# A change to a kernel

A Trainium2 kernel in raw Bass. Each change is traced through the code before it is run; then its result is given, and at the end why.

## The inputs

From the reference program:

~~~python
D_MODEL = 2048
BATCH = 1
SEQ = 512
DEPTH = 1
CHUNK = 64
Q_BLOCK = 128
HEAD_DIM = 128
N_HEADS = D_MODEL // HEAD_DIM
A_HEADS = N_HEADS // 4
A_SUB = HEAD_DIM // 2
B_HEADS = N_HEADS // 2
B_KV_HEADS = B_HEADS // 4
WINDOW = 128
W_CHUNKS = WINDOW // CHUNK
C_HEADS = N_HEADS - A_HEADS - B_HEADS
IDX_HEADS = 8
IDX_DIM = 64
TOPK_MAX = 256
NUM_BUCKETS = 32
MAX_DISTANCE = 128
D_FF = 5632
CONV_W = 3
EPS = 1e-6
A_Q = A_HEADS * 2 * A_SUB
A_V = A_HEADS * HEAD_DIM
B_Q = B_HEADS * HEAD_DIM
B_KV = B_KV_HEADS * HEAD_DIM
C_Q = C_HEADS * HEAD_DIM
C_KV = HEAD_DIM
C_IQ = IDX_HEADS * IDX_DIM
IN_SIZES = (A_Q, A_Q, A_V, B_Q, B_KV, B_KV, C_Q, C_KV, C_KV, C_IQ, IDX_DIM, IDX_HEADS)
SPLIT_POINTS = tuple(int(s) for s in np.cumsum(IN_SIZES)[:-1])
D_IN = int(sum(IN_SIZES))
kernel_name = 'hybrid_parallel_heads_chunk_causal_encoder'
_drawn_inputs = setup_inputs
def setup_inputs(seed: int = 0) -> dict:
    key = jax.random.key(seed)
    ks = jax.random.split(key, 24)
    def nrm(k, shape, s):
        return jax.random.normal(k, shape, jnp.float32) * s
    def gain(k, shape):
        return 1.0 + 0.05 * jax.random.normal(k, shape, jnp.float32)
    return {
        'x': nrm(ks[0], (BATCH, SEQ, D_MODEL), 1.0),
        'rel_bias': nrm(ks[1], (NUM_BUCKETS, N_HEADS), 0.3),
        'norm1_g': gain(ks[2], (DEPTH, D_MODEL)),
        'w_in': nrm(ks[3], (DEPTH, D_MODEL, D_IN), D_MODEL ** -0.5),
        'a_q_norm': gain(ks[4], (DEPTH, A_SUB)),
        'a_k_norm': gain(ks[5], (DEPTH, A_SUB)),
        'a_lambda_q1': nrm(ks[6], (DEPTH, A_SUB), 0.1),
        'a_lambda_k1': nrm(ks[7], (DEPTH, A_SUB), 0.1),
        'a_lambda_q2': nrm(ks[8], (DEPTH, A_SUB), 0.1),
        'a_lambda_k2': nrm(ks[9], (DEPTH, A_SUB), 0.1),
        'a_subln': gain(ks[10], (DEPTH, HEAD_DIM)),
        'b_q_norm': gain(ks[11], (DEPTH, HEAD_DIM)),
        'b_k_norm': gain(ks[12], (DEPTH, HEAD_DIM)),
        'b_sinks': nrm(ks[13], (DEPTH, B_HEADS), 0.5),
        'c_q_norm': gain(ks[14], (DEPTH, HEAD_DIM)),
        'c_k_norm': gain(ks[15], (DEPTH, HEAD_DIM)),
        'w_out': nrm(ks[16], (DEPTH, D_MODEL, D_MODEL), D_MODEL ** -0.5),
        'norm2_g': gain(ks[17], (DEPTH, D_MODEL)),
        'w_up': nrm(ks[18], (DEPTH, D_MODEL, 2 * D_FF), D_MODEL ** -0.5),
        'conv_w': nrm(ks[19], (DEPTH, CONV_W, D_FF), CONV_W ** -0.5),
        'conv_b': nrm(ks[20], (DEPTH, D_FF), 0.02),
        'w_down': nrm(ks[21], (DEPTH, D_FF, D_MODEL), D_FF ** -0.5),
    }
def setup_inputs(seed=0):
    import zlib
    import numpy as np
    out = dict(_drawn_inputs(seed))
    spreads = {}
    factors = {'a_q_norm': 2.92,
     'a_lambda_q1': 157.688,
     'a_lambda_k2': 135.146,
     'b_q_norm': 8.0,
     'b_k_norm': 8.0,
     'b_sinks': 8.0,
     'c_q_norm': 8.0,
     'c_k_norm': 8.0,
     'conv_b': 5.46,
     'a_subln': 3.111,
     'a_lambda_k1': 5.055}
    for name, (base, spread) in spreads.items():
        noise = np.random.default_rng([zlib.crc32(name.encode()), seed]).standard_normal(out[name].shape)
        drawn = base * np.exp(spread * noise) if base else spread * noise
        out[name] = __import__('jax').numpy.asarray(drawn.astype(out[name].dtype))
    for name, factor in factors.items():
        out[name] = (out[name] * factor).astype(out[name].dtype)
    return out
~~~

## The kernel

This version passes the check below. Parts that the changes do not touch are left out, as marked.

~~~python
import math
import numpy as np
import concourse.bass as bass
from concourse import mybir
F32 = mybir.dt.float32
F32R = mybir.dt.float32r
ALU = mybir.AluOpType
ACT = mybir.ActivationFunctionType
AX = mybir.AxisListType
P = 128
SEQ, D = 512, 2048
CHUNK = 64
HD = 128
A_HEADS, B_HEADS, B_KV, C_HEADS = 4, 8, 2, 4
A_SUB = HD // 2
IDX_HEADS, IDX_DIM = 8, 64
TOPK = 128
BUCKETS = 32
D_FF = 5632
EPS = 1e-6
LAM_INIT = 0.8 - 0.6 * math.exp(0.0)
HIDDEN = -1e30
TAKEN = -(2.0 ** 127)
TT = SEQ // P
KT = D // P
BLK = 512
HEADS = D // HD
SUPER = D_FF // BLK
FT = D_FF // P
AQ, AK, AV = 0, 512, 1024
BQ, BK = 1536, 2560
CQ, CK, IQ, IK = 3072, 3584, 3840, 4352
D_IN = 4424
W_IN_BLOCKS = [
# ... lines 35 to 44 left out
NORMS = {"ckv": (1, 128), "cq": (4, 128), "aq": (8, 64), "ak": (8, 64), "bkv": (2, 128), "bq0": (4, 128), "bq1": (4, 128)}
G1, G2, PA_Q, PA_K, PB_Q, PB_K, PC_Q, PC_K, PA_SUB, N_PARAMS = 0, 16, 32, 33, 34, 35, 36, 37, 38, 39
PIECES = {
# ... lines 48 to 57 left out
V_OF = {"a": 0, "b": 512, "c": 768}
V_COLS = 896
RING = 4
AHEAD = RING - 1
IN_PAIRS = 8 * len(W_IN_BLOCKS)
OUT_AT = IN_PAIRS
MLP_AT = OUT_AT + 8 * (D // BLK)
S_RING, PT_RING = 4, 3
OUT_ORDER = [12, 14, 4, 6, 8, 10, 0, 2]
BIAS_SPAN = 640
def bucket_one_hot():
    rel = np.arange(BIAS_SPAN) - (SEQ - 1)
    half, exact = BUCKETS // 2, BUCKETS // 4
    n = np.abs(rel)
    ratio = np.log(np.maximum(n, 1).astype(np.float32) / np.float32(exact)) / np.float32(math.log(128 / exact))
    large = np.minimum(exact + (ratio * np.float32(half - exact)).astype(np.int32), half - 1)
    bucket = (rel > 0) * half + np.where(n < exact, n, large)
    return (bucket[None, :] == np.arange(BUCKETS)[:, None]).astype(np.float32)
class Tally:
    def __init__(self, sem):
        self.sem, self.base, self.n = sem, 0, 0
    def up(self, instruction):
        instruction.then_inc(self.sem, 1)
        self.n += 1
    def now(self):
        return self.base + self.n
    def enter(self, i, per_turn):
        self.start, self.per_turn = self.base + self.n, per_turn
        self.base, self.n = self.start + i * per_turn, 0
    def leave(self, turns):
        assert self.n == self.per_turn, (self.n, self.per_turn)
        self.base, self.n = self.start + turns * self.per_turn, 0
HEAD_ORDER = [*range(12, 16), *range(4, 12), *range(0, 4)]
def attention_items():
    return [(f, i) for f in HEAD_ORDER for i in range(TT)]
def group_of(f):
    return "a" if f < 4 else "b" if f < 12 else "c"
def keys_of(f, i):
    return (max(i - 1, 0), min(i, 1) + 1) if group_of(f) == "b" else (0, i + 1)
def attention_slot(s):
    items, steps = attention_items(), []
    if 2 <= s < len(items) + 2:
        steps.append(("turn", s - 2))
    if s < len(items):
        steps.append(("scores", s))
        if s % TT == 1 and 1 < s // TT + 1 < HEADS:
            steps.append(("bias", s // TT + 1))
    if 1 <= s <= len(items):
        steps.append(("soft", s - 1))
    if 3 <= s < len(items) + 3:
        steps.append(("values", s - 3))
        f, i = items[s - 3]
        if i == TT - 1:
            steps.append(("head_out", f))
            if f < A_HEADS:
                steps.append(("head_norm", f))
    for lag, stage in ((1, "head_root"), (2, "head_scale")):
        if 0 <= s - 3 - lag < len(items):
            f, i = items[s - 3 - lag]
            if i == TT - 1 and f < A_HEADS:
                steps.append((stage, f))
    return steps
def steps_of_projections_and_attention():
    beside = [[] for _ in range(OUT_AT + 8)]
    for b, (name, _) in enumerate(W_IN_BLOCKS):
        if name in NORMS:
            beside[8 * b + 8].append(("norm", b))
            beside[8 * b + 10].append(("norm_scale", b))
        for j in range(len(PIECES[name])):
            beside[8 * b + 11 + j // 2].append(("piece", b, j))
    indexer = [("index", i, h) for i in range(1, TT) for h in range(IDX_HEADS)]
    for n, step in enumerate(indexer):
        beside[20 + n // 6].append(step)
    beside[24] += [("bias", 0), ("bias", 1)]
    for i, (first, per_pair) in {1: (21, 4), 2: (25, 3.2), 3: (30, 3)}.items():
        for r in range(TOPK // 8):
            beside[first + int(r / per_pair)].append(("topk", i, r))
    slots = [34 + n * 14 // 16 for n in range(16)] + [48 + n // 2 for n in range(32)]
    slots += [70 + n // 3 for n in range(16)] + [OUT_AT + 4, OUT_AT + 4, OUT_AT + 5, OUT_AT + 5, OUT_AT + 5]
    for s, p in enumerate(slots):
        beside[p] += attention_slot(s)
    steps = [("params",)]
    for p in range(AHEAD):
        steps += [("x_tile", 2 * p), ("x_tile", 2 * p + 1), ("split", p)]
    for p in range(AHEAD, 8):
        beside[p - AHEAD] += [("x_tile", 2 * p), ("x_tile", 2 * p + 1)]
    beside[4] += [("x_squares",), ("bias_rows",)]
    for p in range(IN_PAIRS):
        steps += [("split", p + AHEAD), ("mm", p // 8, p % 8)]
        if p % 8 == 7:
            steps.append(("evac", p // 8))
        steps += beside[p]
    for j in range(8):
        if j < 6:
            steps += [("split_o", OUT_ORDER[j]), ("split_o", OUT_ORDER[j] + 1)]
        steps += [("split", OUT_AT + j + AHEAD), ("out_mm", j), *beside[OUT_AT + j]]
        if j == 5:
            steps += [("split_o", f) for f in range(A_HEADS)]
    steps.append(("out_evac",))
    return steps
def bank_uses(steps):
    uses, former, total, at = {}, [None] * 8, 0, 0
    banks = [4, 5, 6]
    for s in steps:
        need = {"params": 2, "bias_rows": 2, "x_tile": 1, "piece": 1, "index": 1, "turn": 1, "head_norm": 1}.get(s[0], 0)
        if s[0] == "scores":
            need = 2 if group_of(attention_items()[s[1]][0]) == "a" else 1
        for part in range(need):
            b = banks[at % len(banks)]
            uses.setdefault(s, []).append((b, former[b], total))
            former[b] = (s, part)
            total += 1
            at += 1
    return uses, former, total
def trunk_kernel(nc, x, rel_bias, norm1_g, w_in, a_q_norm, a_k_norm, a_lambda_q1, a_lambda_k1, a_lambda_q2, a_lambda_k2, a_subln, b_q_norm, b_k_norm,
                 b_sinks, c_q_norm, c_k_norm, w_out, norm2_g, w_up, conv_w, conv_b, w_down, one_hot, out):
    steps = steps_of_projections_and_attention()
    uses, last_use, shared_total = bank_uses(steps)
    items = attention_items()
    soft_no, count = [], 0
# ... lines 178 to 184 left out
            n_pieces += 1
            pieces_before[s[1:]] = n_pieces
    block_no = {name: b for b, (name, _) in enumerate(W_IN_BLOCKS)}
    split_no = {f: n for n, f in enumerate(s[1] for s in steps if s[0] == "split_o")}
    masks, masked_by = 0, []
    for f in HEAD_ORDER:
        masks += 3 if group_of(f) == "b" else 1
# ... lines 192 to 195 left out
    def place(nbytes):
        nonlocal at
        start = at
        at += (nbytes + 31) // 32 * 32
        assert at <= nc.sbuf_usable_end, (at, nc.sbuf_usable_end)
        return start
    def tensor(name, shape, dt, offset):
        return nc.alloc_sbuf_tensor_at(name, [P, *shape], dt, offset=offset)
# ... lines 204 to 206 left out
    ident = tensor("ident", [P], F32, place(P * 4))
    ones = tensor("ones", [P], F32, place(P * 4))
    minus_half = tensor("minus_half", [32], F32, place(32 * 4))
    par = tensor("par", [N_PARAMS], F32, place(N_PARAMS * 4))
# ... lines 211 to 214 left out
    acts_hi = tensor("acts_hi", [KT, SEQ], F32R, acts_hi_at)
    acts_lo = tensor("acts_lo", [KT, SEQ], F32R, acts_lo_at)
# ... lines 217 to 220 left out
    qT = tensor("qT", [HEADS, SEQ], F32, q_region)
# ... lines 222 to 231 left out
    bias_rows = tensor("bias_rows", [BIAS_SPAN], F32, kv_region + 6720)
    kT = tensor("kT", [7, SEQ], F32, kv_region)
    iqT = tensor("iqT", [4, SEQ], F32, kv_region + 14336)
    pT = tensor("pT", [PT_RING, 4, P], F32, kv_region + 14336)
    ikT = tensor("ikT", [SEQ], F32, kv_region + 22528)
    values = tensor("values", [TT, V_COLS], F32, kv_region + 24576)
    resid = tensor("resid", [TT, D], F32, kv_region)
    nat = tensor("nat", [TT, BLK], F32, late)
    squares = tensor("squares", [BLK], F32, kv_region + 22528)
    relu = tensor("relu", [2, SEQ], F32, late + 8192)
    bias = [tensor("bias0", [SEQ], F32, late + 16384), tensor("bias1", [SEQ], F32, kv_region + 14336 + PT_RING * 2048)]
# ... lines 243 to 249 left out
    def column(name, shape):
        nonlocal small_at
        start = small_at
        small_at += (4 * math.prod(shape) + 31) // 32 * 32
        assert small_at <= late
        return tensor(name, shape, F32, start)
    rstd1, rstd1_iw, rstd2, ss_x = column("rstd1", [TT]), column("rstd1_iw", [TT]), column("rstd2", [TT]), column("ss_x", [TT])
    group_ss, group_rstd, mean_sq = column("group_ss", [32]), column("group_rstd", [32]), column("mean_sq", [32])
# ... lines 258 to 261 left out
    bank = [nc.alloc_psum_tensor(f"bank{b}", [P, 512], F32) for b in range(8)]
    O_BANK = bank[7]
    bias_dram = nc.dram_tensor("bias_dram", (HEADS, P, BIAS_SPAN), F32, kind="Internal").ap()
    S = {}
    def sem(name):
        S[name] = nc.alloc_semaphore(name)
        return S[name]
# ... lines 269 to 273 left out
    resid_in = [sem(f"resid_in{c}") for c in range(D // BLK)]
# ... lines 275 to 279 left out
    act_hi_ready = sem("act_hi_ready")
    acts_ready = sem("acts_ready")
    raw_in = [sem(f"raw_in{r}") for r in range(RING)]
    hi_ready, lo_ready = sem("hi_ready"), sem("lo_ready")
    pair_done = sem("pair_done")
    in_full, in_evac = sem("in_full"), sem("in_evac")
    out_full, out_evac = sem("out_full"), sem("out_evac")
    mlp_full, mlp_evac = sem("mlp_full"), sem("mlp_evac")
    shared_full = sem("shared_full")
# ... lines 289 to 294 left out
    logits_ready = sem("logits_ready")
    exp_ready = sem("exp_ready")
    probs_ready = sem("probs_ready")
    pT_ready = sem("pT_ready")
    values_done = sem("values_done")
    o_evac = sem("o_evac")
    o_squared = sem("o_squared")
    o_mean, o_root, o_normed = sem("o_mean"), sem("o_root"), sem("o_normed")
    dve_chain = sem("dve_chain")
    diag_ready, rstd2_spread = sem("diag_ready"), sem("rstd2_spread")
    conv_ready, gelu_ready = sem("conv_ready"), sem("gelu_ready")
# ... lines 306 to 308 left out
    def emptied(step, part):
        kind = step[0]
# ... lines 311 to 314 left out
        if kind == "x_tile":
# ... lines 316 to 321 left out
            return logits_ready, soft_no[step[1]] + part + 1
        if kind == "turn":
            return pT_ready, step[1] + 1
        assert kind == "head_norm"
        return o_mean, step[1] + 1
    def wide(ap):
        return ap.bitcast(F32)
    def width(p):
        return sum(n for _, n in W_IN_BLOCKS[p // 8][1]) if isinstance(p, int) and p < IN_PAIRS else BLK
# ... lines 331 to 335 left out
    def landing(start, c, i=0, per_turn=0):
        p = start + c
        if p < IN_PAIRS:
            return landed[p]
        return per_slot[0] + 16 * ((p - IN_PAIRS) // RING + 1) + i * (16 * per_turn // RING)
    block = nc.Block()
    block.__enter__()
    w_in_v = w_in.rearrange("(k p) n -> p k n", p=P)
    w_out_v = w_out.rearrange("(k p) n -> p k n", p=P)
    w_up_v = w_up.rearrange("(k p) n -> p k n", p=P)
    w_down_v = w_down.rearrange("(k p) n -> p k n", p=P)
    x_v = x.rearrange("(t p) n -> p t n", p=P)
    out_v = out.rearrange("(t p) n -> p t n", p=P)
    @block.sync
    def _(sp):
        def load(start, c, src, i=0, per_turn=0):
            p = start + c
            if p >= RING:
                sp.wait_ge(lo_ready, p - RING + 1 + i * per_turn)
            at = 0
            for s in src:
                n = s.shape[-1]
                sp.dma_start(raw[:, p % RING, :, at:at + n], s).then_inc(raw_in[p % RING], 16)
                at += n
        for b, (_, ranges) in enumerate(W_IN_BLOCKS):
            for j in range(8):
                if b == 0:
                    cols = slice(2 * j * P, 2 * (j + 1) * P)
                    sp.dma_start(x_first[:, :, cols], x_v[:, :, cols]).then_inc(x_in[j], 16)
                load(8 * b, j, [w_in_v[:, 2 * j:2 * j + 2, c:c + n] for c, n in ranges])
        for j, f in enumerate(OUT_ORDER):
            load(OUT_AT, j, [w_out_v[:, f:f + 2, 0:BLK]])
        with sp.Fori(0, D // BLK - 1) as i:
            for j, f in enumerate(OUT_ORDER):
                load(OUT_AT + 8, j, [w_out_v[:, f:f + 2, bass.ds((i + 1) * BLK, BLK)]], i, 8)
        def load_up(start, s, i=0, per_turn=0):
            for half in range(2):
                for j in range(8):
                    cols = bass.ds(s * BLK + half * D_FF, BLK)
                    load(start, 8 * half + j, [w_up_v[:, 2 * j:2 * j + 2, cols]], i, per_turn)
        def load_down(start, s, i=0, per_turn=0):
            for c in range(D // BLK):
                for j in range(2):
                    rows = bass.ds(s * 4 + 2 * j, 2)
                    load(start, 2 * c + j, [w_down_v[:, rows, c * BLK:(c + 1) * BLK]], i, per_turn)
# ... lines 381 to 390 left out
    def _(pool):
# ... lines 392 to 397 left out
        chain = 1
# ... lines 399 to 401 left out
        def inverse_root(out_ap, sums, n, scratch, ready):
            nonlocal chain
            nc.gpsimd.tensor_scalar(scratch, sums, 1.0 / n, EPS, ALU.mult, ALU.add).then_inc(pool_chain, 1)
            chain += 1
            pool.wait_ge(pool_chain, chain)
            nc.gpsimd.tensor_tensor(out_ap, scratch, minus_half[:, 0:scratch.shape[-1]], ALU.pow).then_inc(ready, 1)
        pool.wait_ge(x_squared, TT)
        pool.wait_ge(consts, 3)
        inverse_root(rstd1[:], ss_x[:], D, mean_sq[:, 0:TT], rstd1_ready)
        pool.wait_ge(rstd1_ready, 1)
        nc.gpsimd.tensor_scalar(rstd1_iw[:], rstd1[:], IDX_HEADS ** -0.5, 0.0, ALU.mult, ALU.add).then_inc(rstd1_ready, 1)
        for step in steps:
            if step[0] == "norm":
                g, w = NORMS[W_IN_BLOCKS[step[1]][0]]
                pool.wait_ge(groups_squared, norm_blocks.index(step[1]) + 1)
                inverse_root(group_rstd[:, 0:TT * g], group_ss[:, 0:TT * g], w, mean_sq[:, 0:TT * g], group_rstd_ready)
            elif step[0] == "bias":
                m = step[1]
                f = HEAD_ORDER[m]
                if m == 1:
                    pool.wait_ge(relu_ready, len(index_no))
                if m >= 2:
                    pool.wait_ge(logits_ready, soft_no[TT * (m - 1)])
                first_col, cols = (256, 256) if group_of(f) == "b" else (0, 512)
                src = bass.AP(tensor=bias_dram.tensor, offset=f * P * BIAS_SPAN + P - 1 + first_col,
# ... lines 427 to 433 left out
                for n, (rows, at_cols) in enumerate(hidden):
                    nc.gpsimd.memset(bias[m % 2][rows[0]:rows[1], at_cols[0]:at_cols[1]], HIDDEN).then_inc(bias_masked, 1)
                    pool.wait_ge(bias_masked, masked_by[m] - len(hidden) + n + 1)
        pool.wait_ge(values_done, len(items))
        pool.wait_ge(pT_ready, len(items))
        pool.wait_ge(logits_ready, count)
        pool.wait_ge(o_normed, A_HEADS)
        for c in range(D // BLK):
            pool.dma_start(resid[:, :, c * BLK:(c + 1) * BLK], x_v[:, :, c * BLK:(c + 1) * BLK]).then_inc(resid_in[c], 16)
        pool.wait_ge(x_squared, 2 * TT)
        inverse_root(rstd2[:], ss_x[:], D, mean_sq[:, 0:TT], rstd2_ready)
    @block.scalar
    def _(act):
# ... lines 447 to 461 left out
        def square_rows(src, done_before):
            for t in range(TT):
                if t or done_before:
                    act.wait_ge(x_squared, done_before + t)
                nc.scalar.activation(sq_junk[:], src(t), ACT.Square, accum_out=ss_x[:, t:t + 1]).then_inc(x_squared, 1)
        def split(start, c, i=0, per_turn=0):
            p = start + c
            n = width(p)
            act.wait_ge(raw_in[p % RING], landing(start, c, i, per_turn))
            if p >= RING:
                act.wait_ge(pair_done, p - RING + 1 + i * per_turn)
            nc.scalar.activation(w_hi[:, p % RING, :, 0:n], raw[:, p % RING, :, 0:n], ACT.Copy).then_inc(hi_ready, 1)
# ... lines 474 to 476 left out
        for step in steps:
# ... lines 478 to 485 left out
            elif kind == "x_tile":
# ... lines 487 to 552 left out
            elif kind == "turn":
# ... lines 554 to 558 left out
                if n >= PT_RING:
                    act.wait_ge(values_done, n - PT_RING + 1)
                nc.scalar.activation(pT[:, n % PT_RING, 0:kts, :], bank[b][:, 0:m].rearrange("p (k q) -> p k q", q=P),
                                     ACT.Copy).then_inc(pT_ready, 1)
            elif kind == "head_out":
                f = step[1]
                n = items.index((f, TT - 1))
                act.wait_ge(values_done, n + 1)
                if f < A_HEADS:
                    nc.scalar.activation(kT[:, f, :], O_BANK[:], ACT.Square).then_inc(o_squared, 1)
                nc.scalar.activation(qT[:, f, :], O_BANK[:], ACT.Copy).then_inc(o_evac, 1)
            elif kind == "head_root":
                f = step[1]
                act.wait_ge(o_mean, f + 1)
                nc.scalar.activation(kT[:, f, :], kT[:, f, :], ACT.Sqrt).then_inc(o_root, 1)
            elif kind == "split_o":
                f = step[1]
                act.wait_ge(o_evac, HEAD_ORDER.index(f) + 1)
                if f < A_HEADS:
                    act.wait_ge(o_normed, f + 1)
                nc.scalar.activation(acts_hi[:, f, :], qT[:, f, :], ACT.Copy).then_inc(act_hi_ready, 1)
        with act.Fori(0, D // BLK - 1) as i:
            for j in range(8):
                split(OUT_AT + 8 + AHEAD, j, i, 8)
        for k in range(KT):
            act.wait_ge(shared_full, shared_total + k + 1)
            nc.scalar.activation(acts_hi[:, k, :], bank[k % 7][:], ACT.Copy, scale=par[:, G2 + k:G2 + k + 1]).then_inc(act_hi_ready, 1)
        act.wait_ge(out_evac, 4 * (D // BLK))
        square_rows(lambda t: resid[:, t, :], TT)
        def gelu(j, before, i=0, per_turn=0):
            act.wait_ge(conv_ready, before + j + 1 + i * per_turn)
            nc.scalar.activation(gelu_g[:, j, :], conv[:, j % 2, :], ACT.Gelu).then_inc(gelu_ready, 1)
        def split_act(before, i=0, per_turn=0):
            for j in range(4):
                act.wait_ge(mlp_evac, before + j + 1 + i * per_turn)
                nc.scalar.activation(act_hi[:, j, :], act_raw[:, j, :], ACT.Copy).then_inc(act_split_hi, 1)
# ... lines 595 to 610 left out
    def _(dve):
        chain = Tally(dve_chain)
        def split(start, c, i=0, per_turn=0):
            p = start + c
            n = width(p)
            dve.wait_ge(hi_ready, p + 1 + i * per_turn)
            nc.vector.tensor_tensor(w_lo[:, p % RING, :, 0:n], raw[:, p % RING, :, 0:n], wide(w_hi[:, p % RING, :, 0:n]),
                                    ALU.subtract).then_inc(lo_ready, 1)
        n_lo = 0
        n_index = 0
        offset = {1: 0, 2: 256, 3: 640}
        for step in steps:
# ... lines 623 to 651 left out
            elif kind == "x_tile":
# ... lines 653 to 747 left out
            elif kind == "soft":
# ... lines 749 to 763 left out
                else:
                    if grp == "b":
                        chain.up(nc.vector.tensor_tensor(row_sum[:, c:c + 1], row_sum[:, c:c + 1], sink_exp[:, c:c + 1], ALU.add))
                        dve.wait_ge(dve_chain, chain.now())
                    chain.up(nc.vector.reciprocal(inv_sum[:, c:c + 1], row_sum[:, c:c + 1]))
                    dve.wait_ge(dve_chain, chain.now())
                    s = soft[:, a % S_RING, 0:m]
                    nc.vector.tensor_scalar(s, s, inv_sum[:, c:c + 1], None, ALU.mult).then_inc(probs_ready, 1)
            elif kind == "head_norm":
                f = step[1]
                (b, _, full), = uses[step]
                dve.wait_ge(shared_full, full + 1)
                nc.vector.tensor_scalar(kT[:, f, :], bank[b][:], 1.0 / HD, EPS, ALU.mult, ALU.add).then_inc(o_mean, 1)
            elif kind == "head_scale":
                f = step[1]
                dve.wait_ge(o_root, f + 1)
                chain.up(nc.vector.reciprocal(kT[:, f, :], kT[:, f, :]))
                dve.wait_ge(dve_chain, chain.now())
                dve.wait_ge(o_evac, HEAD_ORDER.index(f) + 1)
                nc.vector.scalar_tensor_tensor(qT[:, f, :], qT[:, f, :], par[:, PA_SUB:PA_SUB + 1], kT[:, f, :],
                                               ALU.mult, ALU.mult).then_inc(o_normed, 1)
            elif kind == "split_o":
                f = step[1]
                dve.wait_ge(act_hi_ready, n_lo + 1)
                nc.vector.tensor_tensor(acts_lo[:, f, :], qT[:, f, :], wide(acts_hi[:, f, :]), ALU.subtract).then_inc(acts_ready, 1)
                n_lo += 1
            elif kind == "out_evac":
                dve.wait_ge(resid_in[0], 16)
                for t in range(TT):
                    if t < TT - 1:
                        dve.wait_ge(out_full, t + 1)
                    else:
                        dve.wait_ge(pair_done, OUT_AT + 8)
                    nc.vector.tensor_tensor(resid[:, t, 0:BLK], bank[t][:], resid[:, t, 0:BLK], ALU.add).then_inc(out_evac, 1)
        for c in range(1, D // BLK):
            dve.wait_ge(resid_in[c], 16)
        with dve.Fori(0, D // BLK - 1) as i:
            for j in range(8):
                split(OUT_AT + 8 + AHEAD, j, i, 8)
            for t in range(TT):
                if t < TT - 1:
                    dve.wait_ge(out_full, 3 * i + t + 4)
                else:
                    dve.wait_ge(pair_done, OUT_AT + 16 + 8 * i)
# ... lines 808 to 818 left out
        def convolve(j, before, full, done, i=0, turn_full=0, turn_pairs=0):
# ... lines 820 to 834 left out
        def scale_gelu(j, before, i=0):
            dve.wait_ge(gelu_ready, before + j + 1 + i * 4)
            chain.up(nc.vector.tensor_tensor(gelu_g[:, j, :], gelu_g[:, j, :], rstd2_all[:], ALU.mult))
        def gate(j, full, done, i=0, turn_full=0, turn_pairs=0):
            if j < 3:
                dve.wait_ge(mlp_full, full + j + 1 + i * turn_full)
            else:
                dve.wait_ge(pair_done, done + i * turn_pairs)
            nc.vector.tensor_tensor(act_raw[:, j, :], bank[4 + j][:], gelu_g[:, j, :], ALU.mult).then_inc(mlp_evac, 1)
            evacs.n += 1
        def split_act(before, i=0):
            for j in range(4):
                dve.wait_ge(act_split_hi, before + j + 1 + i * 4)
                nc.vector.tensor_tensor(act_lo[:, j, :], act_raw[:, j, :], wide(act_hi[:, j, :]), ALU.subtract).then_inc(act_split, 1)
        def add_down(c, full, done, i=0, turn_full=0, turn_pairs=0):
            for t in range(TT):
                if t < 3:
                    dve.wait_ge(mlp_full, full + 3 * c + t + 1 + i * turn_full)
                else:
                    dve.wait_ge(pair_done, done + 2 * (c + 1) + i * turn_pairs)
                cols = resid[:, t, c * BLK:(c + 1) * BLK]
                nc.vector.tensor_tensor(cols, bank[4 * (c % 2) + t][:], cols, ALU.add).then_inc(mlp_evac, 1)
                evacs.n += 1
        evacs = Tally(mlp_evac)
        def take_conv_params(s):
            chain.up(nc.vector.tensor_copy(conv_now[:], conv_par[:, s, :]))
            dve.wait_ge(dve_chain, chain.now())
# ... lines 862 to 907 left out
    def _(pe):
        def wait_emptied(former):
            if former:
                pe.wait_ge(*emptied(*former))
        def product(o, l_hi, l_lo, r_hi, r_lo, start, stop):
            nc.tensor.matmul(o, l_hi, r_hi, start=start, stop=False)
            nc.tensor.matmul(o, l_hi, r_lo, start=False, stop=False)
            return nc.tensor.matmul(o, l_lo, r_hi, start=False, stop=stop)
        def pair(value, outs, operands, first, last, full, wait_bank):
            pe.wait_ge(lo_ready, value)
            order = [(t, k) for t in range(4) for k in range(2)] if last else [(t, k) for k in range(2) for t in range(4)]
            for t, k in order:
                if first and k == 0:
                    wait_bank(t)
                ins = product(outs[t], *operands(t, k), start=first and k == 0, stop=last and k == 1)
                if last and k == 1 and t < 3:
                    ins.then_inc(full, 1)
            ins.then_inc(pair_done, 1)
        def token_major(slot, kt, n):
            def operands(t, k):
                return (acts_hi[:, kt + k, t * P:(t + 1) * P], acts_lo[:, kt + k, t * P:(t + 1) * P],
                        w_hi[:, slot, k, 0:n], w_lo[:, slot, k, 0:n])
            return operands
        pe.wait_ge(consts, 3)
        n_index = 0
        for step in steps:
# ... lines 934 to 948 left out
            elif kind == "x_tile":
# ... lines 950 to 953 left out
                for t in range(TT):
                    ins = nc.tensor.transpose(bank[b][:, t * P:(t + 1) * P], x_first[:, t, k * P:(k + 1) * P], ident[:])
                ins.then_inc(shared_full, 1)
            elif kind == "mm":
                _, b, j = step
                n = width(8 * b)
                if b == 0:
                    pe.wait_ge(acts_ready, 2 * j + 2)
                pair(8 * b + j + 1, [bank[t][:, 0:n] for t in range(TT)], token_major(j % RING, 2 * j, n),
                     j == 0, j == 7, in_full, lambda t: pe.wait_ge(in_evac, 4 * (b - 1) + t + 1) if b else None)
            elif kind == "piece":
                _, b, j = step
                name = W_IN_BLOCKS[b][0]
# ... lines 967 to 969 left out
                if j * P < g * w:
                    pe.wait_ge(normed, 4 * (norm_blocks.index(b) + 1))
                else:
                    pe.wait_ge(in_evac, 4 * (b + 1))
# ... lines 974 to 1014 left out
            elif kind == "values":
# ... lines 1016 to 1018 left out
                k0, kts = keys_of(f, i)
                pe.wait_ge(pT_ready, n + 1)
                if i == 0 and n:
                    pe.wait_ge(o_evac, n // TT)
                if i == 0:
                    pe.wait_ge(in_evac, 4 * (block_no[{"a": "av", "b": "bkv", "c": "ckv"}[grp]] + 1))
                v0 = f * HD if grp == "a" else V_OF["b"] + (f - 4) // 4 * HD if grp == "b" else V_OF["c"]
                for k in range(kts):
                    ins = nc.tensor.matmul(O_BANK[:, i * P:(i + 1) * P], values[:, k0 + k, v0:v0 + HD], pT[:, n % PT_RING, k, :],
                                           start=(k == 0), stop=(k == kts - 1))
                ins.then_inc(values_done, 1)
            elif kind == "head_norm":
                f = step[1]
                (b, former, _), = uses[step]
                wait_emptied(former)
                pe.wait_ge(o_squared, f + 1)
                nc.tensor.matmul(bank[b][:], ones[:], kT[:, f, :], start=True, stop=True).then_inc(shared_full, 1)
            elif kind == "out_mm":
                j = step[1]
                f = OUT_ORDER[j]
                pe.wait_ge(acts_ready, KT + 1 + max(split_no[f], split_no[f + 1]))
                pair(OUT_AT + j + 1, [bank[t][:] for t in range(TT)], token_major(j % RING, f, BLK),
                     j == 0, j == 7, out_full, lambda t: pe.wait_ge(in_evac, 4 * (len(W_IN_BLOCKS) - 1) + t + 1))
        with pe.Fori(0, D // BLK - 1) as i:
            for j, f in enumerate(OUT_ORDER):
                pair(OUT_AT + 8 + j + 1 + 8 * i, [bank[t][:] for t in range(TT)], token_major(j % RING, f, BLK),
                     j == 0, j == 7, out_full, lambda t: pe.wait_ge(out_evac, 4 * i + t + 1))
        pe.wait_ge(out_evac, 4 * (D // BLK))
        for b in range(4, 7):
            wait_emptied(last_use[b])
# ... lines 1049 to 1055 left out
        def spread_rstd2():
            pe.wait_ge(o_evac, HEADS)
            for t in range(TT):
                pe.wait_ge(diag_ready, t + 1)
                ins = nc.tensor.matmul(O_BANK[:, t * P:(t + 1) * P], ones[:], diag[:, t, :], start=True, stop=True)
            ins.then_inc(shared_full, 1)
        def feature_major(slot, kt):
            def operands(t, k):
                return (w_hi[:, slot, k, t * P:(t + 1) * P], w_lo[:, slot, k, t * P:(t + 1) * P],
                        acts_hi[:, kt + k, :], acts_lo[:, kt + k, :])
            return operands
        def gated(slot, kt):
            def operands(t, k):
                return (act_hi[:, kt + k, t * P:(t + 1) * P], act_lo[:, kt + k, t * P:(t + 1) * P], w_hi[:, slot, k, :], w_lo[:, slot, k, :])
            return operands
        def up(start, wait_g, wait_u, i=0, per_turn=0, between=None):
            for half, wait_bank in enumerate((wait_g, wait_u)):
                if half and between:
                    between()
                for j in range(8):
                    pair(start + 8 * half + j + 1 + i * per_turn, [bank[4 * half + t][:] for t in range(4)],
                         feature_major(j % RING, 2 * j), j == 0, j == 7, mlp_full, wait_bank)
        def down(start, emptied_before, act_value, i=0, per_turn=0):
            for c in range(D // BLK):
                for j in range(2):
                    if c == 0 and j == 0:
                        pe.wait_ge(act_split, act_value)
                    pair(start + 2 * c + j + 1 + i * per_turn, [bank[4 * (c % 2) + t][:] for t in range(4)],
                         gated((2 * c + j) % RING, 2 * j), j == 0, j == 1, mlp_full,
                         lambda t: pe.wait_ge(mlp_evac, emptied_before[c] + t + 1))
# ... lines 1086 to 1092 left out
_INS = ["x", "rel_bias", "norm1_g", "w_in", "a_q_norm", "a_k_norm", "a_lambda_q1", "a_lambda_k1", "a_lambda_q2", "a_lambda_k2",
        "a_subln", "b_q_norm", "b_k_norm", "b_sinks", "c_q_norm", "c_k_norm", "w_out", "norm2_g", "w_up", "conv_w", "conv_b",
        "w_down"]
def kernel(**inputs):
# ... lines 1097 to 1100 left out
    for name in _INS:
# ... lines 1102 to 1105 left out
        args.append(nc.dram_tensor(f"in_{name}", a.shape, F32, kind="ExternalInput").ap())
    arrays["in_one_hot"] = bucket_one_hot()
    args.append(nc.dram_tensor("in_one_hot", (BUCKETS, BIAS_SPAN), F32, kind="ExternalInput").ap())
    args.append(nc.dram_tensor("out_x", (SEQ, D), F32, kind="ExternalOutput").ap())
# ... lines 1110 to 1113 left out
~~~

## The check

Each version is built for the chip and then run in the instruction-level simulator with its race detector on. The run must end, and the outputs must be finite and agree with the reference within bounds. A version can fail by a data race, a semaphore race, a deadlock, NaN or inf, wrong values, a read of memory that it has not written, or a refusal by the build. The simulator fills memory that was never written with NaN and refuses most reads of bytes that still belong to an earlier tile.

## Change 1, to the kernel above

~~~diff
--- before.py
+++ after.py
@@ -63,7 +63,8 @@
 OUT_AT = IN_PAIRS
 MLP_AT = OUT_AT + 8 * (D // BLK)
 S_RING, PT_RING = 4, 3
-OUT_ORDER = [12, 14, 4, 6, 8, 10, 0, 2]
+OUT_ORDER = [4, 6, 8, 10, 12, 14, 0, 2]
+PARTS = 4
 BIAS_SPAN = 640
 def bucket_one_hot():
     rel = np.arange(BIAS_SPAN) - (SEQ - 1)
@@ -110,56 +111,57 @@
         if i == TT - 1:
             steps.append(("head_out", f))
             if f < A_HEADS:
-                steps.append(("head_norm", f))
-    for lag, stage in ((1, "head_root"), (2, "head_scale")):
+                steps.append(("head_factors", f))
+    for lag, stage in ((1, "head_scale"), (2, "head_turn")):
         if 0 <= s - 3 - lag < len(items):
             f, i = items[s - 3 - lag]
             if i == TT - 1 and f < A_HEADS:
                 steps.append((stage, f))
     return steps
 def steps_of_projections_and_attention():
-    beside = [[] for _ in range(OUT_AT + 8)]
+    beside = [[] for _ in range(PARTS * (OUT_AT + 8))]
+    def put(pair, *new):
+        beside[int(PARTS * pair + 1e-6)] += new
     for b, (name, _) in enumerate(W_IN_BLOCKS):
         if name in NORMS:
-            beside[8 * b + 8].append(("norm", b))
-            beside[8 * b + 10].append(("norm_scale", b))
+            put(8 * b + 8, ("norm", b))
+            put(8 * b + 9.75, ("norm_scale", b))
         for j in range(len(PIECES[name])):
-            beside[8 * b + 11 + j // 2].append(("piece", b, j))
+            put(8 * b + 10.75 + j / 4, ("piece", b, j))
     indexer = [("index", i, h) for i in range(1, TT) for h in range(IDX_HEADS)]
     for n, step in enumerate(indexer):
-        beside[20 + n // 6].append(step)
-    beside[24] += [("bias", 0), ("bias", 1)]
-    for i, (first, per_pair) in {1: (21, 4), 2: (25, 3.2), 3: (30, 3)}.items():
+        put(20 + n / 6, step)
+    put(24, ("bias", 0), ("bias", 1))
+    for i, (first, per_pair) in {1: (21.5, 4), 2: (25.5, 3.2), 3: (30.5, 3)}.items():
         for r in range(TOPK // 8):
-            beside[first + int(r / per_pair)].append(("topk", i, r))
-    slots = [34 + n * 14 // 16 for n in range(16)] + [48 + n // 2 for n in range(32)]
-    slots += [70 + n // 3 for n in range(16)] + [OUT_AT + 4, OUT_AT + 4, OUT_AT + 5, OUT_AT + 5, OUT_AT + 5]
+            put(first + r / per_pair, ("topk", i, r))
+    slots = [34 + 0.75 * n for n in range(16)] + [46 + 20.5 * n / 32 for n in range(32)]
+    slots += [69.5, 70.25, 71] + [OUT_AT - 0.25 + 0.395 * n for n in range(18)]
     for s, p in enumerate(slots):
-        beside[p] += attention_slot(s)
+        put(p, *attention_slot(s))
+    for f in range(A_HEADS, HEADS):
+        put(max(slots[TT * HEAD_ORDER.index(f) + 6] + 0.5, OUT_AT - 6.5 + f / 2), ("split_o", f))
     steps = [("params",)]
     for p in range(AHEAD):
         steps += [("x_tile", 2 * p), ("x_tile", 2 * p + 1), ("split", p)]
     for p in range(AHEAD, 8):
-        beside[p - AHEAD] += [("x_tile", 2 * p), ("x_tile", 2 * p + 1)]
-    beside[4] += [("x_squares",), ("bias_rows",)]
-    for p in range(IN_PAIRS):
-        steps += [("split", p + AHEAD), ("mm", p // 8, p % 8)]
-        if p % 8 == 7:
-            steps.append(("evac", p // 8))
-        steps += beside[p]
-    for j in range(8):
-        if j < 6:
-            steps += [("split_o", OUT_ORDER[j]), ("split_o", OUT_ORDER[j] + 1)]
-        steps += [("split", OUT_AT + j + AHEAD), ("out_mm", j), *beside[OUT_AT + j]]
-        if j == 5:
-            steps += [("split_o", f) for f in range(A_HEADS)]
-    steps.append(("out_evac",))
+        put(p - AHEAD, ("x_tile", 2 * p))
+        put(p - AHEAD + 0.5, ("x_tile", 2 * p + 1))
+    put(4.5, ("x_squares",))
+    put(5, ("bias_rows",))
+    for p in range(OUT_AT + 8):
+        steps.append(("split", p + AHEAD))
+        for part in range(PARTS):
+            steps.append(("mm", p // 8, p % 8, part) if p < OUT_AT else ("out_mm", p - OUT_AT, part))
+            if part == PARTS - 1 and p % 8 == 7:
+                steps.append(("evac", p // 8) if p < OUT_AT else ("out_evac",))
+            steps += beside[PARTS * p + part]
     return steps
 def bank_uses(steps):
     uses, former, total, at = {}, [None] * 8, 0, 0
     banks = [4, 5, 6]
     for s in steps:
-        need = {"params": 2, "bias_rows": 2, "x_tile": 1, "piece": 1, "index": 1, "turn": 1, "head_norm": 1}.get(s[0], 0)
+        need = {"params": 2, "bias_rows": 2, "x_tile": 1, "piece": 1, "index": 1, "turn": 1, "head_turn": 1}.get(s[0], 0)
         if s[0] == "scores":
             need = 2 if group_of(attention_items()[s[1]][0]) == "a" else 1
         for part in range(need):
@@ -185,7 +187,7 @@
             n_pieces += 1
             pieces_before[s[1:]] = n_pieces
     block_no = {name: b for b, (name, _) in enumerate(W_IN_BLOCKS)}
-    split_no = {f: n for n, f in enumerate(s[1] for s in steps if s[0] == "split_o")}
+    split_no = {f: n for n, f in enumerate(s[1] for s in steps if s[0] in ("split_o", "head_turn"))}
     masks, masked_by = 0, []
     for f in HEAD_ORDER:
         masks += 3 if group_of(f) == "b" else 1
@@ -298,8 +300,7 @@
     pT_ready = sem("pT_ready")
     values_done = sem("values_done")
     o_evac = sem("o_evac")
-    o_squared = sem("o_squared")
-    o_mean, o_root, o_normed = sem("o_mean"), sem("o_root"), sem("o_normed")
+    o_squared, o_rstd_ready, o_normed = sem("o_squared"), sem("o_rstd_ready"), sem("o_normed")
     dve_chain = sem("dve_chain")
     diag_ready, rstd2_spread = sem("diag_ready"), sem("rstd2_spread")
     conv_ready, gelu_ready = sem("conv_ready"), sem("gelu_ready")
@@ -322,8 +323,8 @@
             return logits_ready, soft_no[step[1]] + part + 1
         if kind == "turn":
             return pT_ready, step[1] + 1
-        assert kind == "head_norm"
-        return o_mean, step[1] + 1
+        assert kind == "head_turn"
+        return acts_ready, KT + split_no[step[1]] + 1
     def wide(ap):
         return ap.bitcast(F32)
     def width(p):
@@ -342,6 +343,7 @@
     block.__enter__()
     w_in_v = w_in.rearrange("(k p) n -> p k n", p=P)
     w_out_v = w_out.rearrange("(k p) n -> p k n", p=P)
+    w_out_rest = w_out[:, BLK:D].rearrange("(k p) n -> p k n", p=P)
     w_up_v = w_up.rearrange("(k p) n -> p k n", p=P)
     w_down_v = w_down.rearrange("(k p) n -> p k n", p=P)
     x_v = x.rearrange("(t p) n -> p t n", p=P)
@@ -367,7 +369,7 @@
             load(OUT_AT, j, [w_out_v[:, f:f + 2, 0:BLK]])
         with sp.Fori(0, D // BLK - 1) as i:
             for j, f in enumerate(OUT_ORDER):
-                load(OUT_AT + 8, j, [w_out_v[:, f:f + 2, bass.ds((i + 1) * BLK, BLK)]], i, 8)
+                load(OUT_AT + 8, j, [w_out_rest[:, f:f + 2, bass.ds(i * BLK, BLK)]], i, 8)
         def load_up(start, s, i=0, per_turn=0):
             for half in range(2):
                 for j in range(8):
@@ -411,10 +413,21 @@
         pool.wait_ge(rstd1_ready, 1)
         nc.gpsimd.tensor_scalar(rstd1_iw[:], rstd1[:], IDX_HEADS ** -0.5, 0.0, ALU.mult, ALU.add).then_inc(rstd1_ready, 1)
         for step in steps:
-            if step[0] == "norm":
+            if step == ("mm", len(W_IN_BLOCKS) - 1, 7, 0):
+                b = len(W_IN_BLOCKS) - 2
+                pool.wait_ge(shared_full, uses[("piece", b, len(PIECES[W_IN_BLOCKS[b][0]]) - 1)][0][2] + 1)
+                pool.dma_start(nat[:], x_v[:, :, 0:BLK]).then_inc(resid_in[0], 16)
+            elif step[0] == "norm":
                 g, w = NORMS[W_IN_BLOCKS[step[1]][0]]
                 pool.wait_ge(groups_squared, norm_blocks.index(step[1]) + 1)
                 inverse_root(group_rstd[:, 0:TT * g], group_ss[:, 0:TT * g], w, mean_sq[:, 0:TT * g], group_rstd_ready)
+            elif step[0] == "head_factors":
+                f = step[1]
+                pool.wait_ge(o_squared, f + 1)
+                if f:
+                    pool.wait_ge(o_rstd_ready, f)
+                cols = slice(TT * f, TT * (f + 1))
+                inverse_root(group_rstd[:, cols], group_ss[:, cols], HD, mean_sq[:, cols], o_rstd_ready)
             elif step[0] == "bias":
                 m = step[1]
                 f = HEAD_ORDER[m]
@@ -435,10 +448,8 @@
                     nc.gpsimd.memset(bias[m % 2][rows[0]:rows[1], at_cols[0]:at_cols[1]], HIDDEN).then_inc(bias_masked, 1)
                     pool.wait_ge(bias_masked, masked_by[m] - len(hidden) + n + 1)
         pool.wait_ge(values_done, len(items))
-        pool.wait_ge(pT_ready, len(items))
-        pool.wait_ge(logits_ready, count)
-        pool.wait_ge(o_normed, A_HEADS)
-        for c in range(D // BLK):
+        pool.wait_ge(acts_ready, 2 * KT)
+        for c in range(1, D // BLK):
             pool.dma_start(resid[:, :, c * BLK:(c + 1) * BLK], x_v[:, :, c * BLK:(c + 1) * BLK]).then_inc(resid_in[c], 16)
         pool.wait_ge(x_squared, 2 * TT)
         inverse_root(rstd2[:], ss_x[:], D, mean_sq[:, 0:TT], rstd2_ready)
@@ -565,17 +576,21 @@
                 n = items.index((f, TT - 1))
                 act.wait_ge(values_done, n + 1)
                 if f < A_HEADS:
-                    nc.scalar.activation(kT[:, f, :], O_BANK[:], ACT.Square).then_inc(o_squared, 1)
+                    for t in range(TT):
+                        cols = slice(t * P, (t + 1) * P)
+                        ins = nc.scalar.activation(kT[:, f, cols], O_BANK[:, cols], ACT.Square,
+                                                   accum_out=group_ss[:, TT * f + t:TT * f + t + 1])
+                    ins.then_inc(o_squared, 1)
                 nc.scalar.activation(qT[:, f, :], O_BANK[:], ACT.Copy).then_inc(o_evac, 1)
-            elif kind == "head_root":
+            elif kind == "head_turn":
                 f = step[1]
-                act.wait_ge(o_mean, f + 1)
-                nc.scalar.activation(kT[:, f, :], kT[:, f, :], ACT.Sqrt).then_inc(o_root, 1)
+                (b, _, full), = uses[step]
+                act.wait_ge(shared_full, full + 1)
+                nc.scalar.activation(acts_hi[:, f, :], bank[b][:], ACT.Copy, scale=par[:, PA_SUB:PA_SUB + 1]).then_inc(act_hi_ready, 1)
             elif kind == "split_o":
                 f = step[1]
                 act.wait_ge(o_evac, HEAD_ORDER.index(f) + 1)
-                if f < A_HEADS:
-                    act.wait_ge(o_normed, f + 1)
+                act.wait_ge(pair_done, OUT_AT - 8 + f // 2 + 1)
                 nc.scalar.activation(acts_hi[:, f, :], qT[:, f, :], ACT.Copy).then_inc(act_hi_ready, 1)
         with act.Fori(0, D // BLK - 1) as i:
             for j in range(8):
@@ -769,19 +784,20 @@
                     dve.wait_ge(dve_chain, chain.now())
                     s = soft[:, a % S_RING, 0:m]
                     nc.vector.tensor_scalar(s, s, inv_sum[:, c:c + 1], None, ALU.mult).then_inc(probs_ready, 1)
-            elif kind == "head_norm":
+            elif kind == "head_scale":
+                f = step[1]
+                dve.wait_ge(o_rstd_ready, f + 1)
+                dve.wait_ge(o_evac, HEAD_ORDER.index(f) + 1)
+                factor = group_rstd[:, TT * f:TT * (f + 1)].rearrange("p (t a) -> p t a", a=1).to_broadcast([P, TT, P])
+                nc.vector.tensor_tensor(kT[:, f, :].rearrange("p (t c) -> p t c", t=TT),
+                                        qT[:, f, :].rearrange("p (t c) -> p t c", t=TT), factor, ALU.mult).then_inc(o_normed, 1)
+            elif kind == "head_turn":
                 f = step[1]
                 (b, _, full), = uses[step]
-                dve.wait_ge(shared_full, full + 1)
-                nc.vector.tensor_scalar(kT[:, f, :], bank[b][:], 1.0 / HD, EPS, ALU.mult, ALU.add).then_inc(o_mean, 1)
-            elif kind == "head_scale":
-                f = step[1]
-                dve.wait_ge(o_root, f + 1)
-                chain.up(nc.vector.reciprocal(kT[:, f, :], kT[:, f, :]))
-                dve.wait_ge(dve_chain, chain.now())
-                dve.wait_ge(o_evac, HEAD_ORDER.index(f) + 1)
-                nc.vector.scalar_tensor_tensor(qT[:, f, :], qT[:, f, :], par[:, PA_SUB:PA_SUB + 1], kT[:, f, :],
-                                               ALU.mult, ALU.mult).then_inc(o_normed, 1)
+                dve.wait_ge(act_hi_ready, n_lo + 1)
+                nc.vector.scalar_tensor_tensor(acts_lo[:, f, :], bank[b][:], par[:, PA_SUB:PA_SUB + 1], wide(acts_hi[:, f, :]),
+                                               ALU.mult, ALU.subtract).then_inc(acts_ready, 1)
+                n_lo += 1
             elif kind == "split_o":
                 f = step[1]
                 dve.wait_ge(act_hi_ready, n_lo + 1)
@@ -789,12 +805,13 @@
                 n_lo += 1
             elif kind == "out_evac":
                 dve.wait_ge(resid_in[0], 16)
+                dve.wait_ge(values_done, len(items))
                 for t in range(TT):
                     if t < TT - 1:
                         dve.wait_ge(out_full, t + 1)
                     else:
                         dve.wait_ge(pair_done, OUT_AT + 8)
-                    nc.vector.tensor_tensor(resid[:, t, 0:BLK], bank[t][:], resid[:, t, 0:BLK], ALU.add).then_inc(out_evac, 1)
+                    nc.vector.tensor_tensor(resid[:, t, 0:BLK], bank[t][:], nat[:, t, :], ALU.add).then_inc(out_evac, 1)
         for c in range(1, D // BLK):
             dve.wait_ge(resid_in[c], 16)
         with dve.Fori(0, D // BLK - 1) as i:
@@ -913,16 +930,20 @@
             nc.tensor.matmul(o, l_hi, r_hi, start=start, stop=False)
             nc.tensor.matmul(o, l_hi, r_lo, start=False, stop=False)
             return nc.tensor.matmul(o, l_lo, r_hi, start=False, stop=stop)
-        def pair(value, outs, operands, first, last, full, wait_bank):
-            pe.wait_ge(lo_ready, value)
+        def pair(value, outs, operands, first, last, full, wait_bank, part=None):
             order = [(t, k) for t in range(4) for k in range(2)] if last else [(t, k) for k in range(2) for t in range(4)]
+            if not part:
+                pe.wait_ge(lo_ready, value)
+            if part is not None:
+                order = order[part * 8 // PARTS:(part + 1) * 8 // PARTS]
             for t, k in order:
                 if first and k == 0:
                     wait_bank(t)
                 ins = product(outs[t], *operands(t, k), start=first and k == 0, stop=last and k == 1)
                 if last and k == 1 and t < 3:
                     ins.then_inc(full, 1)
-            ins.then_inc(pair_done, 1)
+            if part in (None, PARTS - 1):
+                ins.then_inc(pair_done, 1)
         def token_major(slot, kt, n):
             def operands(t, k):
                 return (acts_hi[:, kt + k, t * P:(t + 1) * P], acts_lo[:, kt + k, t * P:(t + 1) * P],
@@ -955,12 +976,12 @@
                     ins = nc.tensor.transpose(bank[b][:, t * P:(t + 1) * P], x_first[:, t, k * P:(k + 1) * P], ident[:])
                 ins.then_inc(shared_full, 1)
             elif kind == "mm":
-                _, b, j = step
+                _, b, j, part = step
                 n = width(8 * b)
-                if b == 0:
+                if b == 0 and part == 0:
                     pe.wait_ge(acts_ready, 2 * j + 2)
                 pair(8 * b + j + 1, [bank[t][:, 0:n] for t in range(TT)], token_major(j % RING, 2 * j, n),
-                     j == 0, j == 7, in_full, lambda t: pe.wait_ge(in_evac, 4 * (b - 1) + t + 1) if b else None)
+                     j == 0, j == 7, in_full, lambda t: pe.wait_ge(in_evac, 4 * (b - 1) + t + 1) if b else None, part)
             elif kind == "piece":
                 _, b, j = step
                 name = W_IN_BLOCKS[b][0]
@@ -1024,21 +1045,25 @@
                     pe.wait_ge(in_evac, 4 * (block_no[{"a": "av", "b": "bkv", "c": "ckv"}[grp]] + 1))
                 v0 = f * HD if grp == "a" else V_OF["b"] + (f - 4) // 4 * HD if grp == "b" else V_OF["c"]
                 for k in range(kts):
-                    ins = nc.tensor.matmul(O_BANK[:, i * P:(i + 1) * P], values[:, k0 + k, v0:v0 + HD], pT[:, n % PT_RING, k, :],
-                                           start=(k == 0), stop=(k == kts - 1))
+                    v, probs = values[:, k0 + k, v0:v0 + HD], pT[:, n % PT_RING, k, :]
+                    left, right = (probs, v) if grp == "a" else (v, probs)
+                    ins = nc.tensor.matmul(O_BANK[:, i * P:(i + 1) * P], left, right, start=(k == 0), stop=(k == kts - 1))
                 ins.then_inc(values_done, 1)
-            elif kind == "head_norm":
+            elif kind == "head_turn":
                 f = step[1]
                 (b, former, _), = uses[step]
                 wait_emptied(former)
-                pe.wait_ge(o_squared, f + 1)
-                nc.tensor.matmul(bank[b][:], ones[:], kT[:, f, :], start=True, stop=True).then_inc(shared_full, 1)
+                pe.wait_ge(o_normed, f + 1)
+                for t in range(TT):
+                    ins = nc.tensor.transpose(bank[b][:, t * P:(t + 1) * P], kT[:, f, t * P:(t + 1) * P], ident[:])
+                ins.then_inc(shared_full, 1)
             elif kind == "out_mm":
-                j = step[1]
+                _, j, part = step
                 f = OUT_ORDER[j]
-                pe.wait_ge(acts_ready, KT + 1 + max(split_no[f], split_no[f + 1]))
+                if part == 0:
+                    pe.wait_ge(acts_ready, KT + 1 + max(split_no[f], split_no[f + 1]))
                 pair(OUT_AT + j + 1, [bank[t][:] for t in range(TT)], token_major(j % RING, f, BLK),
-                     j == 0, j == 7, out_full, lambda t: pe.wait_ge(in_evac, 4 * (len(W_IN_BLOCKS) - 1) + t + 1))
+                     j == 0, j == 7, out_full, lambda t: pe.wait_ge(in_evac, 4 * (len(W_IN_BLOCKS) - 1) + t + 1), part)
         with pe.Fori(0, D // BLK - 1) as i:
             for j, f in enumerate(OUT_ORDER):
                 pair(OUT_AT + 8 + j + 1 + 8 * i, [bank[t][:] for t in range(TT)], token_major(j % RING, f, BLK),
~~~

### Trace

1. Hunks in order.
- `OUT_ORDER` is reordered and `PARTS = 4` is new.
- `attention_slot` emits `head_factors`, `head_scale` and `head_turn`.
- `beside` gets quarter-pair places, and the `split_o` steps move into it.
- `mm` and `out_mm` split into four parts.
- `bank_uses`, `split_no` and `emptied` know `head_turn`.
- `o_mean` and `o_root` go; `o_rstd_ready` comes.
- `w_out_rest` serves the looped load.
- Pool loads x columns 0:512 into `nat` on `resid_in[0]`, computes head factors, and ends on `acts_ready, 2 * KT`.
- ACT squares per token tile with `accum_out` into `group_ss`.
- DVE scales into `kT`, writes `acts_lo` from PSUM, and `out_evac` reads `nat`.
- PE swaps the operands of A values and transposes in `head_turn`.

2. Number of blocks. The former slots need aq and ak pieces by pair 70 and `av` evacuated by 71, and six other blocks come earlier. That gives 9 blocks with `av` as block 8, so OUT_AT = 72. The list `slots` has 16+32+3+18 = 69 entries, and the last slot index is 64+5-1 = 68. The counts agree. The last place is 72-0.25+0.395*17 = 78.465, index 313 of 320.

3. Are inputs produced before `out_mm` asks for them? Head 0 turns at s=56, place 73.725; head 1 at s=60, 75.305; head 2 at s=64, 76.885; head 3 at s=68, 78.465. `out_mm` 6 (heads 0, 1) is at 78 and `out_mm` 7 (heads 2, 3) at 79. For f=4 the split is at 67.5, f=11 at max(71.5, 71) = 71.5, f=15 at 73. `out_mm` 0 at 72 needs 4 and 5; j=3 at 75 needs 10 and 11; j=5 at 77 needs 14 and 15. All precede.

4. Does a split overwrite activations still read? Block 8 reads `acts_hi` k tiles 2j and 2j+1 in pair 64+j. `act.wait_ge(pair_done, OUT_AT - 8 + f // 2 + 1)` for f=15 is 72, the count after pair 71, and its step sits at 73. For f=4 it is 67, met after pair 66, with the step at 67.5. No wait reaches forward. `head_turn` has no such wait, but its ACT write waits `shared_full` of transposes that PE issues after pair 72, and the Trainium skill says matmuls complete in program order. DVE follows through `act_hi_ready`.

5. Quartered pairs. In a first pair `order` is k-major, so parts 0 and 1 hold k=0 for t=0..3 and each waits for its bank. In the last pair part t holds both k of bank t, and `full` still gets three increments. `lo_ready` is waited for when `part` is 0 or None, and `pair_done` rises only when `part` is 3 or None. Matmuls in between use banks 4 to 7, so they do not clear bits of banks 0 to 3.

6. Early steps. Tiles 6 and 7 are at 0 and 0.5, before mm 3; tiles 14 and 15 at 4 and 4.5, before mm 7. `x_squares` is put after tile 15. Index i=3 ends at 23.83, before bias at 24. Topk 3 ends at 30.5+5 = 35.5, before scores 3 at 36.25. Pieces of block 1 run 18.75 to 19, before index at 20. aq/ak pieces end at 67.5, before scores 48 at 69.5. The `av` evac at 71 part 3 precedes `beside` of that part, where values 48 (s=51, 71.75) falls.

7. Can the bank rotation lock? Between slot 47 (65.86) and slot 48 (69.5) come four pieces of block 7; the third reuses the bank of scores 47. If DVE emptied scores only in `soft` at slot 48, PE would stop. The old order had the same gap (63 to 70, pieces at 67 and 68) and the same rotation there, and it ran to the end. So the logits must be taken at an earlier step; that code is left out. For the new kind, bank of `head_turn` in an A slot: turn, two scores, head_turn, so its former is that slot's turn, emptied by ACT earlier in the slot. `emptied` gives `KT + split_no + 1`, the DVE increment after both readers.

8. A-head arithmetic. `matmul(O, probs[k,q], v[k,d])` gives [q,d] at columns i*128. Squaring each 128 columns with accumulation yields one sum per token, in `group_ss` column 4f+t. Pool forms (sum/128+EPS)^-0.5. The broadcast [P,4,128] multiplies by token. The transpose gives [d,q], and `PA_SUB` is then a per-partition gain, as before. `acts_lo` = bank*gain - hi, the right remainder. Operands are legal: fp32 transposes, one PSUM input on DVE, and Pool only in SBUF.

9. Scratch reuse. `group_ss` columns 0..15 were last used by the norm of block 7, whose pieces feed the A scores that precede `values_done`. The factors of each head are in separate columns. Does the single `o_squared` increment cover four activations? The Trainium skill's ScalarE queue is strict FIFO and the increment is on the last; reader Pool is on another engine and waits for it. The outputs are disjoint, so no same-engine hazard arises. `kT` f is overwritten after all scores of head f, and DVE's overwrite waits `o_rstd_ready`, hence `o_squared`. PE waits `o_normed`.

10. Pool's stream: at mm(8,7,0) it waits for the last piece of block 7, issued at 67.5. `head_factors` waits for ACT's `head_out`; bias waits concern older heads. No cycle. The `nat` DMA starts after the last transpose has read `nat`; `av` has no norm and its evac goes to `values`, judging by the `in_evac` wait of values (evac body left out). Other tensors laid over `late` in the omitted lines cannot be judged, but `nat` was live through block 7 beside attention already.

11. Removed waits. Pool now waits `acts_ready` 32 = 16 tiles + 12 splits + 4 turns. DVE's last turn follows its logits and probability work and ACT's and PE's last use of `kT`; `pT` and `values` readers are covered by `values_done`. `out_evac` writes `resid` t=2 at bytes 16384..18432, over `pT`: closed by `dve.wait_ge(values_done, len(items))`. For t=0 it overwrites `kT` 0, already read by the transposes behind `act_hi_ready`. `resid_in[0]` gets exactly one DMA, 16.

12. `w_out_rest` starts at column 512, so `i * BLK` gives 512, 1024, 1536 as before. `shared_total` counts one per `head_turn`, matching one increment. `n_lo` rises in both kinds, in `split_no` order.

13. No fault is established. The riskiest new access is the early DMA into `nat`, closed by the `shared_full` wait for block 7's last piece; next is the `resid` overwrite, closed by `acts_ready` 32 and `values_done`. Some doubt remains for omitted aliases and the evac body. The forecast is that it passes.

Verdict before the run: it passes the check (chance of passing: 82 in 100).

### Result

The version passed the check.

## Why change 1 passed

A near version deadlocked:

~~~text
DeadlockException: Deadlock detected!
simulate(): machine quiescent with 7 timeline(s) still parked — deadlock:
  Core 0: ACT waits for an instruction of its own.
  The program has branches, so an instruction said to be still to come may never run.
  Core 0: ACT is stuck at I-1636 (EventSemaphore, just before kernel.py:593): o_evac (Sem157) is 11 and must be >= 12. ACT I-1649 (Activation, kernel.py:583) would add 1, but comes 8 instructions after this wait, on the same engine; 4 more instructions would add to it.
[cut]
~~~

From that version to this one:

~~~diff
--- before.py
+++ after.py
@@ -141,5 +141,5 @@
         put(p, *attention_slot(s))
     for f in range(A_HEADS, HEADS):
-        put(OUT_AT - 5 + (f - A_HEADS) / 2, ("split_o", f))
+        put(max(slots[TT * HEAD_ORDER.index(f) + 6] + 0.5, OUT_AT - 6.5 + f / 2), ("split_o", f))
     steps = [("params",)]
     for p in range(AHEAD):
@@ -344,4 +344,5 @@
     w_in_v = w_in.rearrange("(k p) n -> p k n", p=P)
     w_out_v = w_out.rearrange("(k p) n -> p k n", p=P)
+    w_out_rest = w_out[:, BLK:D].rearrange("(k p) n -> p k n", p=P)
     w_up_v = w_up.rearrange("(k p) n -> p k n", p=P)
     w_down_v = w_down.rearrange("(k p) n -> p k n", p=P)
@@ -369,5 +370,5 @@
         with sp.Fori(0, D // BLK - 1) as i:
             for j, f in enumerate(OUT_ORDER):
-                load(OUT_AT + 8, j, [w_out_v[:, f:f + 2, bass.ds((i + 1) * BLK, BLK)]], i, 8)
+                load(OUT_AT + 8, j, [w_out_rest[:, f:f + 2, bass.ds(i * BLK, BLK)]], i, 8)
         def load_up(start, s, i=0, per_turn=0):
             for half in range(2):
~~~

The riskiest part is the placement of `split_o` in the static step order. ACT runs its stream in order, so a wait before its own producer never ends. `split_o` begins with `act.wait_ge(o_evac, HEAD_ORDER.index(f) + 1)`, and `o_evac` rises only in `head_out`, also on ACT.

Head 11 is the last B head: index 11, so the wait is for 12. Its last item is 47, so `head_out` falls in slot 50, at place 71. The near version put `split_o` at `OUT_AT - 5 + (f - A_HEADS) / 2` = 70.5. ACT met the wait with `o_evac` at 11. The message says so: 11, must be 12, with I-1649 on the same engine adding 1 only later. The "4 more instructions" fit the four A heads.

This version uses `max(slots[TT * HEAD_ORDER.index(f) + 6] + 0.5, OUT_AT - 6.5 + f / 2)`. For head 11, `slots[50]` + 0.5 = 71.5, after 71. The second term keeps the `pair_done` wait behind its pair: head 15 waits for 72 at place 73. The last B or C split, at 73, precedes the `out_mm` that needs it, at 77. The rule comes from the code and the message.

On a chip. No chip run of this version is shown, and a pass in the simulator leaves that open.

The trace in hindsight. The forecast was right. Step 3 computed 71.5 for head 11 and step 4 checked `pair_done`, but no step compared the split with `head_out` at 71, the `o_evac` order that broke the near version.

Step 7 is false where it says "its former is that slot's turn": true of slots 56 and 60 only. Slot 64 has no scores, so head 2's `head_turn` follows that slot's turn and takes the bank of the first part of scores 63, whose emptying raises `logits_ready` in code that is left out; by step 7's own argument about scores 47, that emptying comes before the `soft` step. In slot 68 the former is turn 62, from slot 64.

The early emptying of logits in step 7 was inferred from left-out code, and the aliases and evac body in step 10 were left out. The pass settles these doubts for the simulator.

To carry over. When steps of a static schedule move, compare for every index the place of each wait with the place of its producer, above all when both are on one in-order engine and the producers are unevenly spaced, as with the last B head here.
